# A change to a kernel

A Trainium2 kernel in Tile. Each change is traced through the code before it is run; then its result is given, and at the end why.

## The inputs

From the reference program:

~~~python
D_MODEL = 1024
BATCH = 1
SEQ = 1024
DEPTH = 2
GRID_W = 64
CTX_LEN = 256
HEAD = 64
D_RWKV = D_MODEL // 2
H_RWKV = D_RWKV // HEAD
D_CONV = D_MODEL // 4
D_FOUR = D_MODEL - D_RWKV - D_CONV
FOUR_GROUP = 64
G_FOUR = D_FOUR // FOUR_GROUP
LORA_W = 64
LORA_A = 64
LORA_G = 128
D_RWKV_IN = 3 * D_RWKV + 2 * LORA_W + 2 * LORA_A + LORA_G
RWKV_SPLITS = (D_RWKV, 2 * D_RWKV, 3 * D_RWKV, 3 * D_RWKV + LORA_W, 3 * D_RWKV + 2 * LORA_W,
               3 * D_RWKV + 2 * LORA_W + LORA_A, 3 * D_RWKV + 2 * LORA_W + 2 * LORA_A)
D_IN = D_RWKV_IN + 3 * D_CONV + D_FOUR
CONV_W = 3
N_GROUPS = 4
EXPERTS_PER_GROUP = 8
N_EXPERTS = N_GROUPS * EXPERTS_PER_GROUP
TOP_K = 2
D_EXPERT = D_MODEL // 2
MOE_BLOCK = 128
RMS_EPS = 1e-6
GN_EPS = 64e-5
kernel_name = "hybrid_rwkv7_shortconv_fourier_hmoe_dit"
_drawn_inputs = setup_inputs
def setup_inputs(seed: int = 0) -> dict:
    key = jax.random.key(seed)
    k = jax.random.split(key, 32)
    f32 = jnp.float32
    L, D = DEPTH, D_MODEL
    def nrm(i, shape, s):
        return jax.random.normal(k[i], shape, f32) * s
    return {
        "x": nrm(0, (BATCH, SEQ, D), 1.0),
        "c": nrm(1, (BATCH, D), 1.0),
        "ctx": nrm(2, (BATCH, CTX_LEN, D), 1.0),
        "c_ctx": nrm(3, (D,), 1.0),
        "ada_w": nrm(4, (L, D, 6 * D), 0.5 * D ** -0.5),
        "ada_b": nrm(5, (L, 6 * D), 0.02),
        "norm1_g": 1.0 + nrm(6, (L, D), 0.05),
        "norm2_g": 1.0 + nrm(7, (L, D), 0.05),
        "w_in": nrm(8, (L, D, D_IN), D ** -0.5),
        "mu_shift": jax.random.uniform(k[9], (L, D_RWKV_IN), f32),
        "decay_w0": jax.random.uniform(k[10], (L, 2, D_RWKV), f32, -6.0, -1.0),
        "decay_w2": nrm(11, (L, 2, LORA_W, D_RWKV), 0.5 * LORA_W ** -0.5),
        "iclr_a0": nrm(12, (L, 2, D_RWKV), 0.1),
        "iclr_a2": nrm(13, (L, 2, LORA_A, D_RWKV), 0.5 * LORA_A ** -0.5),
        "gate_g2": nrm(14, (L, LORA_G, D_RWKV), LORA_G ** -0.5),
        "k_k": 0.85 + nrm(15, (L, D_RWKV), 0.05),
        "k_a": 1.0 + nrm(16, (L, D_RWKV), 0.05),
        "r_k": nrm(17, (L, H_RWKV, HEAD), 0.1),
        "gn_w": 1.0 + nrm(18, (L, D_RWKV), 0.05),
        "gn_b": nrm(19, (L, D_RWKV), 0.02),
        "conv_w": nrm(20, (L, CONV_W, D_CONV), 0.5),
        "conv_gain": 1.0 + nrm(21, (L, D_CONV), 0.05),
        "four_gain": 1.0 + nrm(22, (L, D_FOUR), 0.05),
        "w_out": nrm(23, (L, D, D), D ** -0.5),
        "router_g_w": nrm(24, (L, D, N_GROUPS), D ** -0.5),
        "router_g_b": nrm(25, (L, N_GROUPS), 0.01),
        "router_e_w": nrm(26, (L, D, N_EXPERTS), D ** -0.5),
        "router_e_b": nrm(27, (L, N_EXPERTS), 0.01),
        "exp_gate": nrm(28, (L, N_EXPERTS, D, D_EXPERT), D ** -0.5),
        "exp_up": nrm(29, (L, N_EXPERTS, D, D_EXPERT), D ** -0.5),
        "exp_down": nrm(30, (L, N_EXPERTS, D_EXPERT, D), D_EXPERT ** -0.5),
        "final_g": 1.0 + nrm(31, (D,), 0.05),
    }
def setup_inputs(seed=0):
    import zlib
    import numpy as np
    out = dict(_drawn_inputs(seed))
    spreads = {}
    factors = {'decay_w2': 4.782,
     'iclr_a0': 5.141,
     'k_a': 2.698,
     'gn_w': 4.719,
     'gn_b': 7.865,
     'conv_gain': 3.537,
     'four_gain': 3.595,
     'router_g_b': 20.278,
     'router_e_b': 21.201,
     'norm2_g': 2.686}
    for name, (base, spread) in spreads.items():
        noise = np.random.default_rng([zlib.crc32(name.encode()), seed]).standard_normal(out[name].shape)
        drawn = base * np.exp(spread * noise) if base else spread * noise
        out[name] = __import__('jax').numpy.asarray(drawn.astype(out[name].dtype))
    for name, factor in factors.items():
        out[name] = (out[name] * factor).astype(out[name].dtype)
    return out
~~~

## The kernel

This version passes the check below. Parts that the changes do not touch are left out, as marked.

~~~python
# ... lines 1 to 6 stand in the diff
from concourse import mybir
F32 = mybir.dt.float32
F32R = mybir.dt.float32r
I32 = mybir.dt.int32
U32 = mybir.dt.uint32
AF = mybir.ActivationFunctionType
OP = mybir.AluOpType
AX = mybir.AxisListType
PSUM = bass.MemoryType.PSUM
DRAM = bass.MemoryType.DRAM
P = 128
D = 1024
L = 1024
LC = 256
T = L + LC
NT = T // P
KD = D // P
# ... lines 24 to 26 left out
NE = 32
FE = 512
C = 64
# ... lines 30 to 41 left out
NL, NH, NW, N2, NS = 14, 16, 9, 2, 14
HT, HC = T // 2, NCH // 2
# ... lines 44 to 47 left out
for _n, _w in (("g1", 8), ("mu", 15), ("w0", 8), ("a0", 8), ("kk", 4), ("ka", 4), ("rk", 4), ("gnw", 4),
# ... lines 49 to 51 left out
NV = _o
class Pace:
# ... lines 54 to 57 left out
    def go(self):
        if self.cost == self.HOLD:
            self.left = 0.0
            self.one(nullcontext())
    def start(self, stream):
        self.stream = stream
        self.cost = next(stream)
    def point(self, mm, weight):
        self.points.append((mm.ins, weight))
    def defer(self, n, fn):
        self.later.append([n, fn])
    def after(self):
        return self.tc.issue_after(self.last)
    def one(self, ctx):
# ... lines 72 to 78 left out
        while self.later and not self.open and (self.cost is None or self.later[0][0] <= 0):
            self.later.pop(0)[1]()
    def feed(self, n):
        points, self.points = self.points, []
        total = sum(w for _, w in points)
        for ins, w in points:
            self.left += w * n / total
            first = True
            while self.cost is not None and self.left > self.cost / 2:
                self.left -= self.cost
                self.one(self.tc.issue_after(ins) if first else nullcontext())
                first = False
    def free(self, n=1e9, until=None):
        while self.cost is not None and n > 0 and not (until and until()):
            n -= self.cost
            self.one(nullcontext())
class K:
    def __init__(self, tc, a):
        self.tc, self.nc, self.a = tc, tc.nc, a
    def vec(self, n, i=0, w=None):
# ... lines 99 to 105 stand in the diff
        return self.sb.tile(shape, dt, name="wk", bufs=NW)
    def st(self, shape, dt):
        self.nst = (self.nst + 1) % NS
# ... lines 109 to 114 stand in the diff
        (eng or nc.vector).tensor_tensor(lo, src, hi.bitcast(F32), op=OP.subtract)
    def consts(self, pool):
        nc, a = self.nc, self.a
        self.ident = pool.tile([P, P], F32, name="ident")
        nc.sync.dma_start(self.ident, a["ident"])
        self.res = pool.tile([P, 6], F32, name="res")
        nc.sync.dma_start(self.res, a["resmask"])
        self.ones = pool.tile([P, P], F32, name="ones")
# ... lines 123 to 131 left out
        self.io = pool.tile([P, P], F32, name="io")
        nc.sync.dma_start(self.io, a["iota"])
# ... lines 134 to 136 left out
        self.tid = pool.tile([P, 2, NT], F32, name="tid")
        nc.sync.dma_start(self.tid[:, 0], a["tokid"])
        nc.vector.tensor_scalar(self.tid[:, 1], self.tid[:, 0], float(T + 1), None, op0=OP.add)
        nc.vector.tensor_scalar(self.tid[:, 0], self.tid[:, 0], 1.0, None, op0=OP.add)
        self.iob = pool.tile([P, 8], F32, name="iob")
        nc.vector.tensor_scalar(self.iob, self.io[:, 0:8], -1000.0, None, op0=OP.add)
        self.cc = pool.tile([P, KD, 2], F32, name="cc")
        cr = pool.tile([P, KD, 2], F32, name="cr")
# ... lines 145 to 147 left out
    def ada(self, cols, wt, bt, ps, dst=None):
        nc, a = self.nc, self.a
        st = {}
        part = [slice(32 * q, 32 * q + 2) for q in range(2 * len(cols))]
        half = [(l, slice(c0 + q * 512, c0 + (q + 1) * 512)) for l, c0 in cols for q in range(2)]
        def loads(k):
            ws = []
            for l, c0 in cols:
                ws.append(wt())
                nc.sync.dma_start(ws[-1], a["ada_w"][l, k * P:(k + 1) * P, c0:c0 + 1024])
            if k == KD - 1:
# ... lines 159 to 161 left out
            return ws
        def work(k, ws):
            if k == 0:
                st["ps"] = ps()
            for q, p in enumerate(part):
                nc.tensor.matmul(st["ps"][p, :], self.cc[:, k, :], ws[q // 2][:, q % 2 * 512:q % 2 * 512 + 512],
                                 start=(k == 0), stop=(k == KD - 1))
            if k < KD - 1:
                return
            b = st["b"]
            for q, (p, (l, cs)) in enumerate(zip(part, half)):
                nc.vector.tensor_tensor(b[p, :], st["ps"][p, :], b[p, :], op=OP.add)
                if dst is None:
                    nc.sync.dma_start(self.mod[l][:, cs], b[p, :])
                    continue
                pt = ps()
                for j in range(4):
                    nc.tensor.matmul(pt[:, 2 * j:2 * j + 2], b[p, j * P:(j + 1) * P], self.ident[p, p], start=True,
                                     stop=True)
                nc.vector.tensor_copy(dst[:, 4 * q:4 * q + 4].rearrange("p q s -> p (q s)"), pt[:, :8])
        return [(lambda k=k: loads(k), lambda ws, k=k: work(k, ws)) for k in range(KD)]
    def norm_tile(self, xt, sp, n=D):
# ... lines 184 to 192 left out
    def begin(self, l):
        tc, nc = self.tc, self.nc
        self.hp = tc.alloc_tile_pool(name="hp", bufs=1, reuse_waits="tile")
        self.hh = self.hp.tile([P, KD, T], F32R, name="hh")
        self.hl_ = self.hp.tile([P, KD, T], F32R, name="hl")
        self.n1 = tc.alloc_tile_pool(name="n1", bufs=2, reuse_waits="tile")
        self.n1p = tc.alloc_tile_pool(name="n1p", bufs=2, space=PSUM, reuse_waits="tile")
        self.am = self.n1.tile([P, 8, 2], F32, name="am", bufs=1)
        self.vt = self.vts[l]
        self.pre = {}
    def begun(self):
        self.n1p.release()
        self.n1.release()
    def weights(self, l, j):
        hp = self.hp
        wr = hp.tile([P, KD, P], F32, name="wr")
        self.nc.sync.dma_start(wr, self.a["w_in"][l, j])
        wh = hp.tile([P, KD, P], F32R, name="wh", bufs=2)
        wl = hp.tile([P, KD, P], F32R, name="wl", bufs=2)
        self.split(wh, wl, wr)
# ... lines 213 to 218 left out
    def norm1(self, t0, xs):
        nc = self.nc
        n, w = len(xs), 1 if t0 < 2 else 0
        for k in range(KD):
            ps = self.n1p.tile([P, 512], F32, name="n1ps", bufs=4)
            for i, xn in enumerate(xs):
                nc.tensor.transpose(ps[:, i * P:(i + 1) * P], xn[:, k * P:(k + 1) * P], self.ident)
            hf = self.n1.tile([P, 512], F32, name="hf", bufs=3)
# ... lines 227 to 232 left out
            sl = slice(t0 * P, (t0 + n) * P)
            self.split(self.hh[:, k, sl], self.hl_[:, k, sl], hf[:, :n * P], nc.gpsimd if k % 4 == 3 else None)
    def start(self, x):
        nc, tc = self.nc, self.tc
        self.begin(0)
        wp = tc.alloc_tile_pool(name="ad", bufs=2, side="right", reuse_waits="tile")
        pp = tc.alloc_tile_pool(name="adp", bufs=1, space=PSUM, reuse_waits="tile")
        w_a = lambda: wp.tile([P, 1024], F32, name="w", bufs=10)
        p_a = lambda: pp.tile([P, 512], F32, name="ps", bufs=2)
        b_a = lambda: wp.tile([P, 512], F32, name="b", bufs=2)
        mc = self.ada([(0, 0), (0, D)], w_a, b_a, p_a, self.mc)
        xs = []
        for t in range(NT):
            xt = wp.tile([P, D], F32, name="xt", bufs=NT)
# ... lines 247 to 249 left out
            xs.append(xt)
# ... lines 251 to 256 left out
        for t0, n in ((0, 2), (2, 4), (6, 4)):
            self.norm1(t0, xs[t0:t0 + n])
        for p in (pp, wp):
            p.release()
        self.begun()
    def inproj(self, l, last):
        nc, tc, a = self.nc, self.tc, self.a
        t0_, ns = (2, 1) if last else (0, 2)
        tl = slice(t0_ * P, T)
        hh, hl = self.hh, self.hl_
        sp = tc.alloc_tile_pool(name="ip", bufs=1, reuse_waits="tile")
        un = tc.alloc_tile_pool(name="un", bufs=1, side="right", reuse_waits="tile")
        pp = tc.alloc_tile_pool(name="ipp", bufs=1, space=PSUM, reuse_waits="tile")
        qp = tc.alloc_tile_pool(name="ipq", bufs=1, space=PSUM, reuse_waits="tile")
        up = tc.alloc_tile_pool(name="unp", bufs=1, space=PSUM, side="right", reuse_waits="tile")
# ... lines 272 to 290 left out
        bk_ = [up, 2]
        def bank():
            return bk_[0].tile([P, 1024], F32, name="ps1", bufs=bk_[1])
        def project(j, use, ctx=True):
            wh, wl = self.pre.pop(j) if j in self.pre else self.weights(l, j)
# ... lines 296 to 317 left out
        def between():
# ... lines 319 to 321 left out
            if loaded:
                work, ws = loaded.pop(0)
# ... lines 324 to 333 left out
        def shifted(j, name, bufs=1, ctx=True):
# ... lines 335 to 352 left out
        def norms(p, k):
            sq = sp.tile([P, T], F32, name="v")
            nc.scalar.activation(sq, k, AF.Square, scale=self.vec("kk", p))
            def late():
                ps = qp.tile([P, 512], F32, name="pl")
# ... lines 358 to 368 left out
        def heads(p, hf, k, inv):
            kk = un.tile([P, HT], F32, name="kk", bufs=2)
# ... lines 371 to 375 left out
            nc.vector.scalar_tensor_tensor(kk, k[:, hf * HT:(hf + 1) * HT], self.vec("kk", p), ps[:, :HT],
                                           op0=OP.mult, op1=OP.mult)
# ... lines 378 to 380 left out
        def gates(p, hf, d, lw, la):
            t0 = hf * HT
# ... lines 383 to 401 left out
        def factors(p, hf, d, r, k, kk, g, kds):
# ... lines 403 to 413 left out
            lo, hi = slice(0, 64), slice(64, 128)
# ... lines 415 to 468 left out
        def inverse(u0, n, eng, new=None):
# ... lines 470 to 484 left out
            def finish():
                if new is None:
                    xt = un.tile([P, 32, 32], F32, name="zt")[:n]
                    nc.scalar.activation(xt, gt.rearrange("q i a -> q a i"), AF.Copy)
                    nc.sync.dma_start(self.diag(self.gD, j0, n), gt)
                else:
                    xs = [qp.tile([P, 512], F32, name=name)[:n].rearrange("q (a i) -> q a i", i=32)
                          for name in ("pq", "pl")]
                    for x, sl in zip(xs, (slice(0, 16), slice(16, 32))):
                        nc.scalar.activation(x, gt[:, :, sl].rearrange("q i a -> q a i"), AF.Copy)
                    nc.sync.dma_start(self.diag(self.gD, j0, n), gt)
                    xt = gt
                    for x, sl in zip(xs, (slice(0, 16), slice(16, 32))):
                        nc.scalar.activation(xt[:, sl], x, AF.Copy)
                nc.sync.dma_start(self.diag(self.xD, j0, n), xt)
            return finish
        def merge(u, new, bank="pq"):
# ... lines 502 to 505 left out
            ro = [(slice(64 * e, 64 * e + 32), slice(64 * e + 32, 64 * e + 64)) for e in range(2)]
            lo, hi = slice(0, 32), slice(32, 64)
# ... lines 508 to 531 left out
        def values(p):
            zo = yield from shifted(8 + p, "v")
            nc.sync.dma_start(self.vT[p], zo)
            def late():
                for t0 in range(0, NT, 4):
                    n = min(4, NT - t0)
                    ps = qp.tile([P, 512], F32, name="pl").rearrange("q (t e d) -> q t e d", e=2, d=C)
# ... lines 539 to 639 left out
        def stream():
# ... lines 641 to 654 left out
            cs_.append(sp.tile([P, T], F32, name="zs"))
# ... lines 656 to 672 left out
        for u, (p, hf, d) in enumerate(units):
# ... lines 674 to 680 left out
            if u % 2 == 0:
                kk, kds = heads(p, hf, rks[p][1], invs[p]), []
# ... lines 683 to 703 left out
        def beside():
# ... lines 705 to 716 left out
            bk_[:] = [tc.alloc_tile_pool(name="ips", bufs=1, space=PSUM, reuse_waits="tile"), 1]
# ... lines 718 to 724 left out
    def fourier2(self, last, sp, pp):
# ... lines 726 to 728 left out
        def first():
# ... lines 730 to 740 left out
        def finish(ps_u, v, m, n=2):
            d = sp.tile([P, 2, 256], F32, name="fd", bufs=2)
            if v is None:
                nc.scalar.activation(d[:m, :n].rearrange("q s c -> q (s c)"), ps_u, AF.Copy)
            else:
                nc.scalar.activation(d[:m, 1], ps_u, AF.Copy)
                nc.vector.tensor_tensor(d[:m, 0], d[:m, 1], v, op=OP.subtract)
                nc.vector.tensor_tensor(d[:m, 1], d[:m, 1], v, op=OP.add)
            sq = sp.tile([P, 256], F32, name="RH", bufs=2)
            ss = sp.tile([P, 2], F32, name="mean", bufs=2)
            for i in range(n):
                nc.scalar.activation(sq[:m], d[:m, i], AF.Square, accum_out=ss[:m, i:i + 1])
            r = sp.tile([P, 2], F32, name="var", bufs=2)
            nc.scalar.activation(r[:m, :n], ss[:m, :n], AF.Sqrt, bias=self.eps[:m, 0:1], scale=1.0 / 256)
            nc.vector.reciprocal(r[:m, :n], r[:m, :n])
            for i in range(n):
                nc.scalar.activation(d[:m, i], d[:m, i], AF.Copy, scale=r[:m, i:i + 1])
            return d
        def middle(_):
            alt, altr, xe = st["alt"], st["altr"], st["xe"]
            ps = pp.tile([P, 2, 256], F32, name="pl")
# ... lines 762 to 766 left out
            ps = pp.tile([P, 2, 256], F32, name="pm")
# ... lines 768 to 774 left out
        SEGS = ((LC, L, (0, 1, 2, 3), "dft_l"), (0, LC, (4,), "dft_c"))
# ... lines 776 to 780 left out
        def rows(s, lt, dt):
            s0, N, tiles, _ = SEGS[s]
            n = len(tiles)
            xe, altr, mid = st["xe"], st["altr"], st["mid"]
            ps = pp.tile([P, 2, 256], F32, name="pl")
# ... lines 786 to 795 left out
            pt = pp.tile([P, 2, 2, P], F32, name="pm")
# ... lines 797 to 800 left out
            lo = 1 if lt == 0 else 0
# ... lines 802 to 809 left out
            t0 = s0 + lt * P
# ... lines 811 to 833 left out
        return bass.AP(tensor=t.tensor, offset=t.offset + m * U_, ap=[[C, C], [U_, n], [1, C]])
    @staticmethod
    def diag(t, b, n):
        return bass.AP(tensor=t.tensor, offset=t.offset + b * Q, ap=[[Q, n], [C, 32], [1, 32]])
    def scan(self, l, last):
        nc, a = self.nc, self.a
        sp, pp = self.sc, self.scp
# ... lines 841 to 848 left out
        def load(d, n):
            hg = seq[d][n]
            ld = self.st
            RLs[d, n] = []
            for e in range(2):
                RL = ld([P, 2, 4, 2, C], F32)
                src = self.rlD[d][e].rearrange("(h s n) q p x -> h n q s (p x)", h=2, s=2)[hg // 5, hg % 5]
                nc.sync.dma_start(RL.rearrange("q s p c t -> q s (p c t)"), src)
                RLs[d, n].append(RL)
            values(d, n)
            AB = ld([P, 2, 4, 2, C], F32)
            nc.sync.dma_start(AB.rearrange("q s p c t -> q (s p c t)"), self.abD[d][hg].rearrange("q s p x -> q (s p x)"))
            ABs[d, n] = AB
            BT = ld([P, 2, 4, 2, C], F32)
            dma = nc.sync.dma_start(BT.rearrange("q c p e d -> q c (p e d)"),
                              self.btD[d][2 * hg:2 * hg + 2].rearrange("c q p x -> q c (p x)"))
            BTs[d, n] = BT
            self.last_load = dma.ins
        def order(d):
            return (1, 0) if d else (0, 1)
        def values(d, n):
            VS = self.st([P, 2, 2, 4, C], F32)
            VSs[d, n] = VS
            t0 = 2 * seq[d][n] * C
# ... lines 873 to 875 left out
        def step(d, n, i):
# ... lines 877 to 881 left out
            RS = pp.tile([P, 2, 4, C], F32, name="pR", bufs=2)
            YU = pp.tile([P, 2, 4, C], F32, name="pU", bufs=2)
# ... lines 884 to 903 left out
            nxt = (n, order(d)[1]) if i == 0 else (n + 1, order(d)[0]) if n < 9 else None
# ... lines 905 to 945 left out
    def reader(self, l):
        nc, a = self.nc, self.a
        sp, pp = self.sp, self.scp
# ... lines 949 to 1006 left out
    def weights_out(self, l):
        self.wo = []
        for k in range(KD):
            wr = self.ld([P, D], F32)
            self.nc.sync.dma_start(wr, self.a["w_out"][l, k * P:(k + 1) * P, :])
            wk = [self.hl([P, D], F32R) for _ in range(2)]
# ... lines 1013 to 1018 left out
    def outproj(self, l, last, xin, xmid, hx, readout, ots, route):
        nc, a = self.nc, self.a
        sp, pp = self.sp, self.pp
# ... lines 1022 to 1043 left out
        def transposed(src, k4, hT):
            pt = self.scp.tile([P, 4, P], F32, name="pU", bufs=2)
            for k in range(4):
                kk = k4 * 4 + k
                nc.tensor.transpose(pt[:, k, :], src[:, kk * P:(kk + 1) * P], self.ident)
            nc.scalar.activation(hT[:, k4 * 4:k4 * 4 + 4], pt, AF.Copy)
        def routing(hT):
            pr = pp.tile([P, 36], F32, name="pm")
            for k in range(KD):
                nc.tensor.matmul(pr, hT[:, k, :], rw[:, k, :], start=(k == 0), stop=(k == KD - 1))
            return pr
        def offset(md):
            hT = self.wk([P, KD, P], F32)
            for k4 in range(2):
                transposed(md[1], k4, hT)
            md[3] = sp.tile([P, 36], F32, name="lb", bufs=2)
            nc.vector.tensor_tensor(md[3], routing(hT), rb, op=OP.add)
        def project(t, ot, md, i, pair, near, at):
            tk = slice(t * P, (t + 1) * P)
            oo = [self.wk([P, KD, P], F32R) for _ in range(2)]
            self.split(oo[0], oo[1], ot, nc.gpsimd)
            xt = self.ld([P, D], F32)
            nc.sync.dma_start(xt, xin[tk, :])
            m = self.wk([P, D], F32)
            hT = self.wk([P, KD, P], F32)
            for n in range(2):
                fs = slice(n * 512, (n + 1) * 512)
                ps = pp.tile([P, 512], F32, name="pA", bufs=2)
                for k in range(KD):
                    for q, (o, w_) in enumerate(((0, 0), (0, 1), (1, 0))):
                        nc.tensor.matmul(ps, oo[o][:, k, :], w[k][w_][:, fs], start=(k == 0 and q == 0),
                                         stop=(k == KD - 1 and q == 2))
# ... lines 1076 to 1080 left out
                jobs.append([at[n], lambda n=n: transposed(m, n, hT)])
            nc.sync.dma_start(xmid[tk, :], xt)
            sq = h = self.ld([P, D], F32)
# ... lines 1084 to 1086 left out
            nc.scalar.activation(r, ss, AF.Sqrt, bias=self.eps[:, 0:1], scale=1.0 / D)
# ... lines 1088 to 1090 left out
            def logits():
# ... lines 1092 to 1094 left out
                if i == 1:
                    rt = route(pair, self.lgt)
                    next(rt)
                    jobs.append([R_AT[near][0], lambda: next(rt)])
                    jobs.append([R_AT[near][1], lambda: next(rt, None)])
            jobs.append([at[2], logits])
        pairs = self.pairs(last)
        w_a = lambda: self.xg()
        p_a = lambda: pp.tile([P, 512], F32, name="pl")
        adas = [] if last else self.ada([(l + 1, 0), (l + 1, D)], w_a, lambda: w_a()[:, :512], p_a, self.mc)
        md = None
        for j, pair in enumerate(pairs):
            if j == 0 or pairs[j - 1] == (0, 1):
                md = [*modulation(1 if pair == (0, 1) else 0), None]
                jobs.append([3, lambda md=md: offset(md)])
            for i, t in enumerate(pair):
# ... lines 1111 to 1116 left out
                project(t, ots.pop(t), md, i, pair, j == len(pairs) - 2, T_AT[i + 1 if pair == pairs[-1] else 0])
        while jobs:
            point()
    NOV = 18
    def router(self, last, R):
        nc, a = self.nc, self.a
        sp, pp = self.sp, self.pp
        V = nc.vector
        NOV = self.NOV
        def tl(shape, name, dt=F32, bufs=1):
            return self.sb.tile([P] + shape, dt, name="rt_" + name, bufs=bufs)
# ... lines 1128 to 1131 left out
        io, tri, iob = self.io, self.tri, self.iob
# ... lines 1133 to 1135 left out
        def onehot(vals, w, pre):
# ... lines 1137 to 1139 left out
            V.tensor_tensor(eq, vals, bc(mx, w), op=OP.is_equal)
# ... lines 1141 to 1144 left out
            V.tensor_tensor(eq, ib, bc(mn, w), op=OP.is_equal)
            return mx, eq
        def route(pair, lg):
# ... lines 1148 to 1163 left out
            for c, oh in enumerate((oh1, oh2)):
# ... lines 1165 to 1169 left out
            yield
            rk = pp.tile([P, n, 32], F32, name="pm")
# ... lines 1172 to 1179 left out
            rb_ = []
            for c in range(2):
                for i in range(n):
                    ro = tl([P], "ro", bufs=4)
                    V.tensor_scalar(ro, io, r[:, c, i], None, op0=OP.is_equal)
                    bo = tl([32], "bo", bufs=4)
                    V.tensor_scalar(bo, M[:, c, i], self.tid[:, c, pair[i]:pair[i] + 1], None, op0=OP.mult)
                    rb_.append((ro, bo))
            yield
            pid = pp.tile([P, 32], F32, name="pm")
            for i, (ro, bo) in enumerate(rb_):
                nc.tensor.matmul(pid, ro, bo, start=(i == 0), stop=(i == 3))
            V.tensor_tensor(ids, ids, pid, op=OP.add)
# ... lines 1193 to 1200 left out
            for i, t in enumerate(pair):
                V.tensor_copy(R["gate"][:, t, 0:1], den[:, i])
                V.tensor_tensor(R["gate"][:, t, 1:2], den[:, i], ed[:, i], op=OP.mult)
            for c in range(2):
                t2 = tl([n, 32], "t2", bufs=2)
                V.tensor_tensor(t2, M[:, c], io[:, None, 0:32].to_broadcast([P, n, 32]), op=OP.mult)
                e = tl([n, 1], "e", bufs=2)
                V.tensor_reduce(e, t2, AX.X, OP.add)
                for i, t in enumerate(pair):
                    V.tensor_copy(ea[:, c, t], e[:, i])
                    V.tensor_copy(ra[:, c, t], r[:, c, i])
        def rows(dst_g, dst_s, val, w):
            z = tl([w], "z")
            V.tensor_scalar(z, val, 0.0, 1e6, op0=OP.is_equal, op1=OP.mult)
            s = tl([w], "s")
            V.tensor_scalar(s, val, float(T), float(-T), op0=OP.is_gt, op1=OP.mult)
            V.scalar_tensor_tensor(z, z, -1.0, val, op0=OP.add, op1=OP.add)
            V.tensor_tensor(dst_g, z, s, op=OP.add)
            V.tensor_copy(dst_s, z)
        def primary():
            rows(R["gat"][:, 0:NE], R["sca"][:, 0:NE], ids, 32)
# ... lines 1222 to 1231 stand in the diff
            V.tensor_tensor(c9, cnt[:, :, None].to_broadcast([P, 32, 9]), thr[:, None, :].to_broadcast([P, 32, 9]),
                            op=OP.is_gt)
            ov = tl([32], "ov")
            V.tensor_reduce(ov, c9, AX.X, OP.add)
            oe = tl([32], "oe")
            on = tl([32], "on")
            V.memset(on, 1.0)
            V.tensor_tensor_scan(oe, on, ov, 0.0, op0=OP.mult, op1=OP.add)
            os_ = tl([32], "os")
            V.tensor_tensor(os_, oe, ov, op=OP.subtract)
            V.tensor_copy(R["nov"], oe[0:1, 31:32])
            xq = tl([NOV, 32], "xq")
            V.tensor_tensor(xq, oe[:, None, :].to_broadcast([P, NOV, 32]),
                            io[:, 0:NOV, None].to_broadcast([P, NOV, 32]), op=OP.is_le)
            xs = tl([NOV], "xs")
# ... lines 1247 to 1253 stand in the diff
                V.tensor_tensor(b9, r.to_broadcast([P, m, 9]), thr[:, None, :].to_broadcast([P, m, 9]), op=OP.is_ge)
                b = tl([m, 1], "b")
                V.tensor_reduce(b, b9, AX.X, OP.add)
                eq = tl([m, 32], "eq")
                V.tensor_tensor(eq, e.to_broadcast([P, m, 32]), io[:, None, 0:32].to_broadcast([P, m, 32]), op=OP.is_equal)
                V.tensor_tensor(eq, eq, os_[:, None, :].to_broadcast([P, m, 32]), op=OP.mult)
                o = tl([m, 1], "o")
                V.tensor_reduce(o, eq, AX.X, OP.add)
                V.tensor_tensor(o, o, b, op=OP.add)
# ... lines 1263 to 1277 stand in the diff
        nc, tc, a = self.nc, self.tc, self.a
        sp, pp = self.sp, self.pp
# ... lines 1280 to 1325 stand in the diff
                    for i, (xi, wi) in enumerate(PASS):
                        nc.tensor.matmul(o, x.xT[xi][:, kk, :], w[wi][:, k, :], start=(kk == 0 and i == 0),
                                         stop=(kk == KD - 1 and i == 2))
        def act(x):
            x.s = self.sb.tile([P, 512], F32, name="s2", bufs=N2)
# ... lines 1331 to 1374 stand in the diff
            ex = nc.values_load(R["ovx"][0:1, bass.ds(i, 1)], min_val=0, max_val=NE - 1)
            ix = []
            for n in ("gat", "sca"):
                idx = sp.tile([P, 1], I32, name="idx" + n, bufs=1)
# ... lines 1379 to 1391 stand in the diff
        self.nc.sync.dma_start(xt, xmid[t * P:(t + 1) * P, :])
        return xt
    def combine(self, l, last, xmid, yb, R, xout, xts):
        nc, a = self.nc, self.a
        sp, sb = self.n1, self.sb
        rw_ = {}
        if not last:
            self.scales()
        def row(src):
            r = self.xg()
            nc.sync.dma_start(r, src[None, :].to_broadcast([P, D]))
            return r
        fg = row(a["final_g"]) if last else None
        xs, t0 = [], 2 if last else 0
        for t in range(2 if last else 0, NT):
            w = 1 if t < 2 else 0
            if w not in rw_:
                rw_[w] = row(self.mod[l][w, 5 * D:6 * D])
# ... lines 1410 to 1412 left out
            tk = slice(t * P, (t + 1) * P)
            xt = xts.pop(0) if xts else self.residual(xmid, t)
            y0 = sp.tile([P, D], F32, name="y0", bufs=5)
            nc.sync.dma_start(y0, yb[t * P:(t + 1) * P, :])
            y1 = sp.tile([P, D], F32, name="y1", bufs=3)
            nc.sync.dma_start(y1, yb[T + t * P:T + (t + 1) * P, :])
            nc.scalar.activation(y0, y0, AF.Copy, scale=R["gate"][:, t, 0:1])
# ... lines 1420 to 1425 left out
            nc.scalar.activation(r, ss, AF.Sqrt, bias=self.eps[:, 0:1], scale=1.0 / D)
            nc.vector.reciprocal(r, r)
            if last:
                nc.vector.scalar_tensor_tensor(xt, xt, r, fg, op0=OP.mult, op1=OP.mult)
                nc.sync.dma_start(xout[(t - 2) * P:(t - 1) * P, :], xt)
                continue
            nc.sync.dma_start(xout[tk, :], xt)
            nc.vector.tensor_scalar(y0, xt, r, None, op0=OP.mult)
            xs.append(y0)
            if t % 2:
                self.norm1(t0, xs)
                t0, xs = t + 1, []
def dft(n, scale):
    k = np.arange(n)
    ang = 2 * np.pi * ((k[:, None] * k[None, :]) % n) / n
    return (np.cos(ang) * scale), (np.sin(ang) * scale)
def host(inputs):
    f = lambda v: np.ascontiguousarray(np.asarray(v), dtype=np.float32)
    I = {k: np.asarray(v) for k, v in inputs.items()}
    A = {}
    A['x0'] = f(np.concatenate([I['ctx'][0], I['x'][0]], 0))
    A['cc'] = f(np.stack([I['c'][0], I['c_ctx']], -1).reshape(8, 128, 2).transpose(1, 0, 2))
    A['ada_w'] = f(I['ada_w']); A['ada_b'] = f(I['ada_b'])
    A['w_in'] = f(I['w_in'].reshape(2, 8, 128, 23, 128).transpose(0, 3, 2, 1, 4))
    cols = []
    def col(v):
        cols.append(v.reshape(2, -1, 128).transpose(0, 2, 1))
    col(I['norm1_g']); col(I['mu_shift']); col(I['decay_w0'].reshape(2, -1)); col(I['iclr_a0'].reshape(2, -1))
    col(I['k_k']); col(I['k_a']); col(I['r_k'].reshape(2, -1)); col(I['gn_w']); col(I['gn_b'])
    col(I['conv_w'].reshape(2, -1)); col(I['conv_gain']); col(I['four_gain']); col(I['norm2_g'])
    col(I['ada_b'])
    A['vecs'] = f(np.concatenate(cols, -1))
    p = np.arange(128)
    rm = np.zeros((128, 6), np.float32)
    for j in range(4): rm[:, j] = p % 4 == j
    for j in range(2): rm[:, 4 + j] = p % 2 == j
    A['resmask'] = rm
    A['ident'] = np.eye(128, dtype=np.float32)
    c, s = dft(64, 1.0)
    z = np.zeros((64, 64))
    A['dft_ch'] = f(np.concatenate([np.block([[c, z], [z, c]]), np.block([[s, z], [z, s]])], 1))
    for n, nm in ((1024, 'dft_l'), (256, 'dft_c')):
        c, s = dft(n, 1 / np.sqrt(n * 64))
        m = np.stack([c, s])[:, :n // 2, :n // 2]
        k = n // 256
        A[nm] = f(m.reshape(2, k, 128, k, 128).transpose(3, 2, 0, 1, 4))
    alt = (1.0 - 2.0 * (np.arange(128) % 2))[:, None] / np.sqrt(np.array([1024.0, 256.0]) * 64)[None, :]
    A['alt_c'] = f(alt)
    A['alt_r'] = f(alt.T[None])
    return A
def host2(A, inputs):
    f = lambda v: np.ascontiguousarray(np.asarray(v), dtype=np.float32)
    I = {k: np.asarray(v) for k, v in inputs.items()}
    A['decay_w2'] = f(I['decay_w2'].reshape(2, 128, 512)); A['iclr_a2'] = f(I['iclr_a2'].reshape(2, 128, 512)); A['gate_g2'] = f(I['gate_g2'])
    i = np.arange(64)
    s, t = i[:, None], i[None, :]
    m = np.zeros((128, 2, 2, 128), np.float32)
    ab = -1.0 * (s < t)
    for d in range(2):
        if d == 0: rb, ak, rk = s <= t, s < t, s <= t
        else: rb, ak, rk = s + t <= 63, s + t > 63, s >= t
        m[0:64, d, 0] = np.concatenate([ab, rb], 1); m[64:, d, 0] = np.concatenate([ak, rk], 1)
        m[0:64, d, 1] = np.concatenate([ak, rk], 1); m[64:, d, 1] = np.concatenate([ab, rb], 1)
    A['amask'] = m
    return A
def host3(A, inputs):
    f = lambda v: np.ascontiguousarray(np.asarray(v), dtype=np.float32)
    I = {k: np.asarray(v) for k, v in inputs.items()}
    A['w_out'] = f(I['w_out'])
    rw = np.concatenate([I['router_g_w'], I['router_e_w']], -1)
    A['router_w'] = f(rw.reshape(2, 8, 128, 36).transpose(0, 2, 1, 3))
    A['router_b'] = f(np.concatenate([I['router_g_b'], I['router_e_b']], -1))
    A['norm2_g'] = f(I['norm2_g']); A['final_g'] = f(I['final_g'])
    A['iota'] = f(np.broadcast_to(np.arange(128), (128, 128)))
# ... lines 1500 to 1506 stand in the diff
    k = K(tc, a)
    dp = tc.alloc_tile_pool(name="scratch", bufs=1, space=DRAM)
    def dram(name, shape):
        return dp.tile(shape, F32, name=name)
    k.mod = [dram(f"mod{l}", [2, 6 * D]) for l in range(DEPTH)]
    k.rlD = [[dram(f"rlD{d}{e}", [NCH, P, 4, 2 * C]) for e in range(2)] for d in range(2)]
    k.abD = [dram(f"abD{d}", [NCH // 2, P, 2, 4, 2 * C]) for d in range(2)]
# ... lines 1514 to 1518 left out
    k.oT = dram("oT", [KD, P, T])
# ... lines 1520 to 1524 left out
    xs = [a["x0"], dram("x1", [T, D])]
    xmid, hx = dram("xmid", [T, D]), dram("hx", [T, D])
    yb = dram("yb", [2 * T, D])
    cp = tc.alloc_tile_pool(name="const", bufs=1)
    k.consts(cp)
    vts = []
    for l in range(DEPTH):
        vts.append(cp.tile([P, NV], F32, name=f"vt{l}"))
        nc.sync.dma_start(vts[l], a["vecs"][l])
    nb = NE + k.NOV
    k.vts = vts
    R = {"gate": cp.tile([P, NT, 2], F32, name="gate"), "gat": cp.tile([P, nb], I32, name="gat"),
         "sca": cp.tile([P, nb], I32, name="sca"), "nov": cp.tile([1, 1], I32, name="nov"),
         "ovx": cp.tile([1, k.NOV], I32, name="ovx")}
    k.start(xs[0])
    for l in range(DEPTH):
        last = l == DEPTH - 1
        beside = k.inproj(l, last)
        k.sc = tc.alloc_tile_pool(name="sc", bufs=2, side="right", reuse_waits="tile")
        k.scp = tc.alloc_tile_pool(name="scp", bufs=1, space=PSUM, side="right", reuse_waits="tile")
        fill = None
        for step, _ in enumerate(k.scan(l, last)):
            if fill is None:
# ... lines 1548 to 1553 stand in the diff
                wout, ots, early, begun = k.weights_out(l), {}, [], step
            b = step - begun
            if F_AT[0] * b // F_AT[1] > F_AT[0] * (b - 1) // F_AT[1]:
                next(fill, None)
            next(wout, None)
            if step >= E_AT[0]:
                if not early:
                    early = [(t, readout(t, True)) for t in k.pairs(last)[0]]
                    plan = [0, 1] + [None] * E_AT[1] + [0, 1]
                if plan:
                    i = plan.pop(0)
                    if i is not None:
                        with tc.issue_after(k.last_load):
                            next(early[i][1])
        assert fill is not None
        for g in (fill, wout):
            for _ in g:
                pass
        for t, g in early or [(t, readout(t)) for t in k.pairs(last)[0]]:
            ots[t] = k.whole(g)
        k.sc.release()
        k.sb = tc.alloc_tile_pool(name="v", bufs=2, side="right", reuse_waits="tile")
        route, primary, finish = k.router(last, R)
# ... lines 1577 to 1585 stand in the diff
        else:
            k.begin(l + 1)
        k.combine(l, last, xmid, yb, R, out if last else xs[1], xts)
        if last:
            k.n1.release()
        else:
            k.begun()
        k.sb.release()
    cp.release()
    dp.release()
def kernel(**inputs):
    from concourse.bass_utils import run_bass_kernel_spmd
    A = host3(host2(host(inputs), inputs), inputs)
    nc = bacc.Bacc("TRN2", target_bir_lowering=False, num_devices=1)
    arrays, args = {}, {}
    for n, v in A.items():
        arrays[f"in_{n}"] = v
        args[n] = nc.dram_tensor(f"in_{n}", v.shape, mybir.dt.from_np(v.dtype), kind="ExternalInput").ap()
    out = nc.dram_tensor("out_y", (L, D), F32, kind="ExternalOutput").ap()
# ... lines 1605 to 1607 left out
    return np.asarray(r.results[0]["out_y"]).reshape(1, L, D)
~~~

## The check

Each version is built for the chip and then run in the instruction-level simulator with its race detector on. The run must end, and the outputs must be finite and agree with the reference within bounds. A version can fail by a data race, a semaphore race, a deadlock, NaN or inf, wrong values, a read of memory that it has not written, or a refusal by the build. The simulator fills memory that was never written with NaN and refuses most reads of bytes that still belong to an earlier tile. Tile gives a tile its slot at its first write; tiles of one tag take their slots in the order in which the code first writes them, while other ready work may be reordered; a deadlock over slots is found when the kernel is built.

## Change 1, to the kernel above

~~~diff
--- before.py
+++ after.py
@@ -1,6 +1,6 @@
 import math
 import numpy as np
-from contextlib import nullcontext
+from contextlib import contextmanager, nullcontext
 import concourse.bass as bass
 import concourse.tile as tile
 import concourse.bacc as bacc
@@ -99,7 +99,9 @@
         o, ww = VOFF[n]
         return self.vt[:, o + i:o + i + (w or 1)]
     def ld(self, shape, dt):
-        return self.sp.tile(shape, dt, name="ld", bufs=NL)
+        return self.lp.tile(shape, dt, name="ld", bufs=NL)
+    def ld2(self):
+        return self.lp.tile([P, 2 * D], F32, name="ld2", bufs=NL // 2)
     def hl(self, shape, dt):
         return self.sp.tile(shape, dt, name="hl", bufs=NH)
     def wk(self, shape, dt):
@@ -109,6 +111,23 @@
         return self.sc.tile(shape, dt, name=f"st{self.nst}", bufs=1)
     def xg(self):
         return self.sb.tile([P, D], F32, name="xg", bufs=3)
+    @contextmanager
+    def in_order(self):
+        tc = self.tc
+        cur = self.nc.cur_bb
+        traced = cur.bb.instructions
+        first = traced[-1]
+        yield
+        assert self.nc.cur_bb is cur
+        start = next(k for k in reversed(range(len(traced))) if traced[k] is first) + 1
+        before = {}
+        for i in traced[start:]:
+            if i.engine == mybir.EngineType.SP:
+                continue
+            if i.engine in before:
+                tc.add_manual_dep(i, before[i.engine], mybir.DependencyInfo(mybir.DependencyClass.NoSync,
+                                                                            mybir.DependencyReason.DATA), reason="in_order")
+            before[i.engine] = i.name
     def split(self, hi, lo, src, eng=None):
         nc = self.nc
         nc.scalar.activation(hi, src, AF.Copy)
@@ -1222,10 +1241,12 @@
         def finish():
             t0 = 2 if last else 0
             m = NT - t0
+            yield
             ct = pp.tile([P, 32], F32, name="pl")
             nc.tensor.matmul(ct, self.ones, S, start=True, stop=True)
             cnt = tl([32], "cnt")
             V.tensor_copy(cnt, ct)
+            yield
             thr = tl([9], "thr")
             V.tensor_scalar(thr, io[:, 1:10], 128.0, None, op0=OP.mult)
             c9 = tl([32, 9], "c9")
@@ -1247,7 +1268,10 @@
             V.tensor_reduce(xs, xq, AX.X, OP.add)
             V.tensor_scalar(xs, xs, 31.0, None, op0=OP.min)
             V.tensor_copy(R["ovx"], xs[0:1, :])
-            pid = pp.tile([P, NOV], F32, name="pl")
+            val = tl([NOV], "val")
+            V.memset(val, 0.0)
+            yield
+            yield
             for c in range(2):
                 r, e = ra[:, c, t0:], ea[:, c, t0:]
                 b9 = tl([m, 9], "b9")
@@ -1263,15 +1287,21 @@
                 V.tensor_tensor(o, o, b9[:, :, 0:1], op=OP.mult)
                 V.tensor_scalar(o, o, -1.0, None, op0=OP.add)
                 V.scalar_tensor_tensor(b, b, -128.0, r, op0=OP.mult, op1=OP.add)
-                for i in range(m):
-                    ro = tl([P], "ro", bufs=4)
-                    V.tensor_scalar(ro, io, b[:, i], None, op0=OP.is_equal)
-                    bo = tl([32], "bo", bufs=4)
-                    V.tensor_scalar(bo[:, :NOV], io[:, 0:NOV], o[:, i], self.tid[:, c, t0 + i:t0 + i + 1],
-                                    op0=OP.is_equal, op1=OP.mult)
-                    nc.tensor.matmul(pid, ro, bo[:, :NOV], start=(c == 0 and i == 0), stop=(c == 1 and i == m - 1))
-            val = tl([NOV], "val")
-            V.tensor_copy(val, pid)
+                for i0 in range(0, m, 2):
+                    rb_ = []
+                    for i in (i0, i0 + 1):
+                        ro = tl([P], "ro", bufs=4)
+                        V.tensor_scalar(ro, io, b[:, i], None, op0=OP.is_equal)
+                        bo = tl([32], "bo", bufs=4)
+                        V.tensor_scalar(bo[:, :NOV], io[:, 0:NOV], o[:, i], self.tid[:, c, t0 + i:t0 + i + 1],
+                                        op0=OP.is_equal, op1=OP.mult)
+                        rb_.append((ro, bo))
+                    yield
+                    pid = pp.tile([P, NOV], F32, name="pl")
+                    for i, (ro, bo) in enumerate(rb_):
+                        nc.tensor.matmul(pid, ro, bo[:, :NOV], start=i == 0, stop=i == 1)
+                    V.tensor_tensor(val, val, pid, op=OP.add)
+                    yield
             rows(R["gat"][:, NE:], R["sca"][:, NE:], val, NOV)
         return route, primary, finish
     def experts(self, l, hx, yb, R, finish, xmid, t0):
@@ -1280,46 +1310,42 @@
         xgs = [self.xg() for _ in range(3)]
         for xg in xgs:
             nc.gpsimd.memset(xg, 0.0)
-        PIECES = [("exp_gate", 2), ("exp_up", 2)] * 4 + [("exp_down", 1)] * 4
         class Expert:
             pass
-        def load(x):
-            e = x.e
-            for i, (name, kh) in enumerate(PIECES):
-                src = a[name][l, e] if isinstance(e, int) else a[name][l, bass.ds(e, 1)].rearrange("o d f -> (o d) f")
-                h = i // 2 if i < 8 else i - 8
-                w = self.ld([P, kh, src.shape[1]], F32)
-                nc.sync.dma_start(w, src.rearrange("(k q) f -> q k f", q=P)[:, h * kh:(h + 1) * kh, :])
-                x.ws.append(w)
-                yield
-        def expert(e, gat, sca, xg, nxt=None):
+        def expert(e, gat, sca, xg):
             x = Expert()
-            x.e, x.xg, x.sca, x.nxt, x.ws, x.head = e, xg, sca, nxt, [], False
-            x.load = load(x)
+            x.e, x.xg, x.sca, x.w, x.cut = e, xg, sca, {}, {}
             nc.gpsimd.indirect_dma_start(out=xg, out_offset=None, in_=hx,
                                          in_offset=bass.IndirectOffsetOnAxis(ap=gat, axis=0),
                                          bounds_check=T - 1, oob_is_err=False)
             return x
-        def cut(x, i):
-            w = x.ws[i]
-            hi, lo = (self.hl(list(w.shape), F32R) for _ in range(2))
-            self.split(hi, lo, w, nc.gpsimd if i in (3, 9) or x.head and i < 8 else None)
-            if x.nxt is not None:
-                next(x.nxt.load)
-            return hi, lo
-        def turn(x):
-            x.xT = [self.wk([P, KD, P], F32R) for _ in range(2)]
-            for k4 in range(2):
-                pt = pp.tile([P, 4, P], F32, name=("pm", "pl")[k4])
-                for k in range(4):
-                    kk = k4 * 4 + k
-                    nc.tensor.transpose(pt[:, k, :], x.xg[:, kk * P:(kk + 1) * P], self.ident)
-                self.split(x.xT[0][:, k4 * 4:k4 * 4 + 4], x.xT[1][:, k4 * 4:k4 * 4 + 4], pt)
-            x.g = self.scp.tile([P, 512], F32, name="pR", bufs=2)
-            x.u = self.scp.tile([P, 512], F32, name="pU", bufs=2)
+        def load(x, i):
+            e = x.e
+            name, h = ("exp_gu", i) if i < 4 else ("exp_dn", i - 4)
+            src = a[name][l, e, h] if isinstance(e, int) else a[name][l, bass.ds(e, 1), h].rearrange("o q f -> (o q) f")
+            w = self.ld2()
+            nc.sync.dma_start(w, src)
+            x.w[i] = w.rearrange("q (g k f) -> q g k f", g=2, k=2 if i < 4 else 1)
+        def cut(x, *pieces, pool=None):
+            for i in pieces:
+                w = x.w[i // 2][:, i % 2]
+                hi, lo = (self.hl(list(w.shape), F32R) for _ in range(2))
+                self.split(hi, lo, w, nc.gpsimd if i == pool else None)
+                x.cut[i] = hi, lo
+        def turn(x, k4):
+            if k4 == 0:
+                x.xT = [self.wk([P, KD, P], F32R) for _ in range(2)]
+            pt = pp.tile([P, 4, P], F32, name=("pl", "pm")[k4])
+            for k in range(4):
+                kk = k4 * 4 + k
+                nc.tensor.transpose(pt[:, k, :], x.xg[:, kk * P:(kk + 1) * P], self.ident)
+            self.split(x.xT[0][:, k4 * 4:k4 * 4 + 4], x.xT[1][:, k4 * 4:k4 * 4 + 4], pt)
         PASS = ((0, 0), (0, 1), (1, 0))
         def up(x, h):
-            gw, uw = cut(x, 2 * h), cut(x, 2 * h + 1)
+            if h == 0:
+                x.g = self.scp.tile([P, 512], F32, name="pR", bufs=2)
+                x.u = self.scp.tile([P, 512], F32, name="pU", bufs=2)
+            gw, uw = x.cut.pop(2 * h), x.cut.pop(2 * h + 1)
             for k in range(2):
                 kk = 2 * h + k
                 for o, w in ((x.g, gw), (x.u, uw)):
@@ -1331,44 +1357,97 @@
             nc.scalar.activation(x.s, x.g, AF.Sigmoid)
             nc.vector.tensor_tensor(x.s, x.s, x.g, op=OP.mult)
             nc.vector.tensor_tensor(x.s, x.s, x.u, op=OP.mult)
+        def turned(x):
+            pt = pp.tile([P, 4, P], F32, name="pm")
+            x.h = self.wk([P, 2, 4, P], F32R)
+            for f2 in (slice(0, 2), slice(2, 4)):
+                for f in range(f2.start, f2.stop):
+                    nc.tensor.transpose(pt[:, f, :], x.s[:, f * P:(f + 1) * P], self.ident)
+                self.split(x.h[:, 0, f2], x.h[:, 1, f2], pt[:, f2])
         def down(x):
-            pt = pp.tile([P, 4, P], F32, name="pm")
+            x.y = [pp.tile([P, 512], F32, name="pA", bufs=2) for _ in range(2)]
             for f in range(4):
-                nc.tensor.transpose(pt[:, f, :], x.s[:, f * P:(f + 1) * P], self.ident)
-            h = self.wk([P, 2, 4, P], F32R)
-            self.split(h[:, 0], h[:, 1], pt)
-            y = [pp.tile([P, 512], F32, name="pA", bufs=2) for _ in range(2)]
-            for f in range(4):
-                dw = cut(x, 8 + f)
+                dw = x.cut.pop(8 + f)
                 for i, (hi_, wi) in enumerate(PASS):
                     for n in range(2):
-                        nc.tensor.matmul(y[n], h[:, hi_, f, :], dw[wi][:, 0, n * 512:(n + 1) * 512],
+                        nc.tensor.matmul(x.y[n], x.h[:, hi_, f, :], dw[wi][:, 0, n * 512:(n + 1) * 512],
                                          start=(f == 0 and i == 0), stop=(f == 3 and i == 2))
+        def out(x):
             o = self.wk([P, D], F32)
             for n in range(2):
-                nc.scalar.activation(o[:, n * 512:(n + 1) * 512], y[n], AF.Copy)
+                nc.scalar.activation(o[:, n * 512:(n + 1) * 512], x.y[n], AF.Copy)
             nc.gpsimd.indirect_dma_start(out=yb, out_offset=bass.IndirectOffsetOnAxis(ap=x.sca, axis=0), in_=o,
                                          in_offset=None, bounds_check=2 * T - 1, oob_is_err=False)
         def slot(e):
             return expert(e, R["gat"][:, e:e + 1], R["sca"][:, e:e + 1], xgs[e % 3])
-        x = slot(0)
-        for _ in x.load:
-            pass
-        x.nxt, x.head = slot(1), True
-        turn(x)
-        up(x, 0)
+        order = [(0, i) for i in range(4)]
         for e in range(NE):
-            for h in range(1, 4):
-                up(x, h)
-            act(x)
-            if x.nxt is not None:
-                turn(x.nxt)
-                x.nxt.nxt = slot(e + 2) if e + 2 < NE else None
-                up(x.nxt, 0)
-            down(x)
-            x = x.nxt
-            if e == 2:
-                finish()
+            order += [(e + 1, 0)] * (e + 1 < NE) + [(e, 4), (e, 5)] + [(e + 1, i) for i in (1, 2, 3)] * (e + 1 < NE)
+        asked = iter(order)
+        xs = {}
+        def ask():
+            e, i = next(asked, (None, None))
+            if e is not None:
+                load(xs[e], i)
+        late = finish()
+        with self.in_order():
+            for e in range(3):
+                xs[e] = slot(e)
+            for _ in range(NL // 2):
+                ask()
+            x = xs[0]
+            for h in range(3):
+                cut(x, 2 * h, 2 * h + 1)
+                ask()
+            turn(x, 0)
+            turn(x, 1)
+            turn(xs[1], 0)
+            up(x, 0)
+            cut(x, 6, 7)
+            ask()
+            cut(xs[1], 0)
+            for e in range(NE):
+                x, n1, n2 = xs[e], xs.get(e + 1), xs.get(e + 2)
+                if e:
+                    out(xs.pop(e - 1))
+                if e + 3 < NE:
+                    xs[e + 3] = slot(e + 3)
+                if n1:
+                    cut(n1, 1)
+                    ask()
+                if e >= 2:
+                    next(late, None)
+                up(x, 1)
+                cut(x, 8)
+                if n1:
+                    turn(n1, 1)
+                cut(x, 9)
+                ask()
+                up(x, 2)
+                cut(x, 10, 11)
+                ask()
+                up(x, 3)
+                if e >= 2:
+                    next(late, None)
+                act(x)
+                if n1:
+                    up(n1, 0)
+                    cut(n1, 2, 3, pool=3)
+                    ask()
+                turned(x)
+                if n2:
+                    turn(n2, 0)
+                down(x)
+                if n1:
+                    cut(n1, 4, 5)
+                    ask()
+                    cut(n1, 6, 7)
+                    ask()
+                if n2:
+                    cut(n2, 0)
+            for _ in late:
+                pass
+            out(x)
         xts = [self.residual(xmid, t) for t in range(t0, t0 + 4)]
         nov = nc.values_load(R["nov"], min_val=0, max_val=self.NOV)
         with tc.For_i(0, nov, 1) as i:
@@ -1379,13 +1458,18 @@
                 nc.vector.tensor_copy(idx, R[n][:, bass.ds(i + NE, 1)])
                 ix.append(idx)
             x = expert(ex, ix[0], ix[1], xgs[0])
-            for _ in x.load:
-                pass
-            turn(x)
+            for i in range(6):
+                load(x, i)
+            turn(x, 0)
+            turn(x, 1)
             for h in range(4):
+                cut(x, 2 * h, 2 * h + 1)
                 up(x, h)
             act(x)
+            turned(x)
+            cut(x, 8, 9, 10, 11)
             down(x)
+            out(x)
         return xts
     def residual(self, xmid, t):
         xt = self.wk([P, D], F32)
@@ -1500,7 +1584,9 @@
     i = np.arange(128)
     A['tri'] = f(i[:, None] < i[None, :])
     A['tokid'] = f(np.arange(10)[None, :] * 128 + i[:, None])
-    for n in ('exp_gate', 'exp_up', 'exp_down'): A[n] = f(I[n])
+    gu = np.stack([I['exp_gate'], I['exp_up']], 2).reshape(2, 32, 2, 4, 2, 128, 512)
+    A['exp_gu'] = f(gu.transpose(0, 1, 3, 5, 2, 4, 6).reshape(2, 32, 4, 128, 2048))
+    A['exp_dn'] = f(I['exp_down'].reshape(2, 32, 2, 2, 128, 1024).transpose(0, 1, 2, 4, 3, 5).reshape(2, 32, 2, 128, 2048))
     return A
 def trace(tc, a, out):
     nc = tc.nc
@@ -1548,6 +1634,7 @@
                 if next(beside, True) is None:
                     continue
                 k.sp = tc.alloc_tile_pool(name="w", bufs=2, reuse_waits="tile")
+                k.lp = tc.alloc_tile_pool(name="ldp", bufs=1, reuse_waits="tile")
                 k.pp = tc.alloc_tile_pool(name="wp", bufs=1, space=PSUM, reuse_waits="tile")
                 readout = k.reader(l)
                 fill = k.fill(k.fourier2(last, k.sp, k.pp))
@@ -1577,9 +1664,12 @@
         with tc.issue_after(k.last_load):
             k.outproj(l, last, xs[l], xmid, hx, readout, ots, route)
         primary()
+        k.lp.release()
+        k.lp = tc.alloc_tile_pool(name="lde", bufs=1, reuse_waits="tile")
         xts = k.experts(l, hx, yb, R, finish, xmid, 2 if last else 0)
         k.scp.release()
         k.pp.release()
+        k.lp.release()
         k.sp.release()
         if last:
             k.n1 = tc.alloc_tile_pool(name="n1", bufs=2, reuse_waits="tile")
~~~

### Trace

1. Hunks in order.
   - Import of `contextmanager`.
   - `ld` moves from pool `sp` to pool `lp`. New `ld2` is [P, 2048] F32, 8 KiB per partition, 7 slots.
   - `in_order` adds NoSync edges between successive instructions of each engine except SP.
   - `finish` becomes a generator. `ct` and the `pid` tiles use PSUM tag `pl`, and `val` accumulates in SBUF.
   - `experts` is rewritten: `load`, `cut`, `turn`, `up`, `act`, `turned`, `down`, `out`, on tags `ld2`, `hl`, `wk`, `xg`, `pl`, `pm`, `pA`, `pR`, `pU`.
   - The overflow loop is re-sequenced.
   - The host packs `exp_gu` and `exp_dn`.
   - `lp` is allocated after `sp`, released and re-allocated before `experts`, and released before `sp`.

2. Host layout. Is the packed weight the old weight? `np.stack(..., 2)` gives (2,32,2,1024,512). The reshape names the axes l,e,g,h,k,q,f with row = 256h+128k+q. Transpose (0,1,3,5,2,4,6) gives l,e,h,q,g,k,f, and [128,2048] holds g·1024+k·512+f. `load` views it as `(g k f)` with g=2, k=2. Piece i takes `x.w[i // 2][:, i % 2]`, so 2h is gate and 2h+1 is up, [P,2,512], and `kk = 2*h + k` matches the row block. For down, 512 = (h,g,q) and piece 8+2h+g is row block 2h+g; `x.cut.pop(8 + f)` uses f=2h+g. `dw[wi][:, 0, ...]` fits [P,1,1024]. The layout agrees.

3. `ld2` slots. The order is (0,0),(0,1),(0,2),(0,3),(1,0),(0,4),(0,5),(1,1),(1,2),(1,3),(2,0),(1,4),(1,5),(2,1),... Seven asks fill the slots. In the prologue the cuts of 0/1, 2/3 and 4/5 finish tiles (0,0), (0,1), (0,2), each before its ask: (1,1),(1,2),(1,3). After 6/7 comes (2,0). In trip e=0, `cut(n1, 1)` ends (1,0), then (1,4); 8,9 end (0,4), then (1,5); 10,11, then (2,1); n1's 2,3, then (2,2); 4,5, then (2,3); 6,7, then (3,0). That last ask needs `xs[3]`, which `slot(e + 3)` put there at the top of the trip. There are six asks and six finished tiles per trip. At e=31 `asked` is exhausted and `ask` does nothing. Every load precedes its cut in the code, and no load needs a later cut.

4. `hl`, 16 slots, two per piece. After the prologue: pieces 2..7 of x and 0 of n1, 14 slots. Trip: `cut(n1,1)` 16; `up(x,1)` 12; 8 and 9 back to 16; `up(x,2)` 12; 10, 11 make 16; `up(x,3)` 12; `up(n1,0)` 8; n1's 2,3 make 12; `down` leaves 4; n1's 4..7 make 12; n2's 0 makes 14. The state is periodic. Under strict rotation, eight pieces back from x8 is x2 (used by `up(x,1)`), from n2 it is x6 (`up(x,3)`), from n4 it is n0 (`up(n1,0)`), from n6 it is x8 (`down`). Each last reader is earlier in the code.

5. `wk`, 9 slots. At most xT of n1 and n2 (4), `x.h` 1 and one `o`, plus x's two xT before they die: at most 8. [P,2,4,P] is 4 KiB, as before. In the overflow loop there are 4 residuals, 2 xT, h and o, giving 8. `s2` has two slots and `act` fills one per trip, read by `turned` in the same trip.

6. `xg`. Does `slot(e + 3)` overwrite rows still needed? It writes `xgs[e % 3]`. Expert e's second `turn` ran in trip e-1 (or the prologue), so both reads are earlier and ordered by tile tracking. Rows out of bounds keep finite earlier data because of the `memset`, and the scatter drops them.

7. PSUM. `pA` 2, `pl` 1, `pm` 1, `pR` 2, `pU` 2 make 8 banks, unchanged. `pl` is held by `turn(.,0)`, `ct` or `pid`, and each is read out before the next yield or tile. `pm` alternates between `turn(n1,1)` and `turned(x)`, each read at once. `pA` of expert e-1 is read by `out` at the top of trip e, before `down(x)` writes new ones. `pR`/`pU` of n1 come after `act(x)`, with two slots.
   `turned` writes half a bank, reads it, and writes the other half. Is that a bank conflict? The Trainium skill's PSUM page demands ordering by bank × quadrant; the accesses are all in one tile, where Tile serializes pairs of engines on a bank. `start` clearing bits leaves the data, and each half is read only after its own transposes.

8. `up` at kk. `up(n1,0)` and `up(x,1)` read kk 0..3, made by `turn(.,0)`; `up(x,2)` reads 4,5 made by `turn(n1,1)` in the trip before, or in the prologue for e=0. Keys 0 and 1 of n1 are cut in the previous trip (or prologue) and at the trip's top. Key 3 goes to Pool with SBUF operands, legal for it. At e=30 `n2` is None and at e=31 `n1` is None; every use is guarded.

9. `finish`. m is 10 or 8, so `(i0, i0 + 1)` never overruns. `val` is zeroed before the first add. Each `pid` has a start on its first matmul and stop on its second; the add takes one PSUM input. `ro`/`bo` have 4 slots and two are live across a yield. `b`, `o`, `thr`, `os_` survive the yields, since their `rt_` tags are next written only at c=1, after the last use. Yields total 1+1+2+20=24; trips 2..31 give 60 pulls, and the tail loop drains any rest. `R["nov"]` and the columns from NE on are therefore written before `values_load` and the overflow loop. Token ids sum as small integers, so regrouping changes nothing.

10. `in_order`. Does an edge point backwards? `tc.add_manual_dep(i, before[i.engine], ...)` goes from the later instruction to the earlier name, the same direction as `issue_after`'s edge. All edges agree with code order, and steps 3 to 7 show code order needs no later release, so no cycle arises. SP is left free, and after the first seven its loads wait for slots that earlier cuts free. The block holds no `If`, `For_i` or `values_load`, which supports the `cur_bb` assertion. That `traced` grows in place rests on the builder, which no printed line settles.

11. Pools. `lp` sits directly above `sp` on the left; `sb` and `sc` are on the right, `pp` in PSUM. Releasing `lp`, allocating `lde`, then releasing `lp` before `sp` keeps stack order. 14·4 KiB equals 7·8 KiB, so the space does not grow. `hx` and `xmid` DMAs read `ld` tiles before the release, and `reuse_waits="tile"` carries those waits. `weights_out` results live in `hl`, which stays. Hidden lines might hold an `ld` tile past the release, but outproj's jobs are drained by `while jobs`.

12. Overflow loop: six `ld2` loads of 7, at most 16 `hl`, cuts before each `up` and `down`, then `out`. The dynamic source has shape [1,128,2048] and folds to [128,2048].

13. Weighing. No data, slot or bank fault is found. The riskiest new access is the gather of `slot(e + 3)` into the reused `xgs`, closed by `turn(n1, 1)` in the preceding trip; next is the `traced` list in `in_order`. The forecast is a pass.

Verdict before the run: it passes the check (chance of passing: 85 in 100).

### Result

The version passed the check. It also gave the right result on a Trainium2 chip.

## Why change 1 passed

A near version deadlocked:

~~~text
DeadlockException: Deadlock detected!
Tile xg_16646 (needed by I-16647, InstDMACopy from kernel.py::1486) is waiting for a slot of tag 'xg' (without tag= or offset=, a tile's tag is its name) of pool 'v' (bufs=3); all of that tag's slots are held by xg_10618, xg_10619, xg_10620.
Tile pl_11194 (needed by I-11195, InstMatmult from kernel.py::1341) is waiting for a slot of tag 'pl' (without tag= or offset=, a tile's tag is its name) of pool 'wp' (bufs=1); all of that tag's slots are held by pl_11152.
[cut]
~~~

From that version to this one:

~~~diff
--- before.py
+++ after.py
@@ -1245,7 +1245,7 @@
             ct = pp.tile([P, 32], F32, name="pl")
             nc.tensor.matmul(ct, self.ones, S, start=True, stop=True)
-            yield
             cnt = tl([32], "cnt")
             V.tensor_copy(cnt, ct)
+            yield
             thr = tl([9], "thr")
             V.tensor_scalar(thr, io[:, 1:10], 128.0, None, op0=OP.mult)
~~~

The place most easily broken is the single-slot PSUM tag `pl`, shared by `ct`, `pid` and `turn(.,0)`, while `in_order` pins every engine but SP to code order. In trip e=2 the second `next(late, None)` issues the `ct` matmul. Here `V.tensor_copy(cnt, ct)` follows at once, before `yield`, so the only reader of `ct` precedes `turn(n2, 0)` on Vector and the slot can be freed.

The near version yields between matmul and copy. The trip then traces `turn(n2, 0)`, whose `pt` needs the `pl` slot. Its split puts a Vector subtract ahead of the copy, which is traced only at the next pull, in trip 3. `pt` waits for the release of `ct`, the release waits for the copy, the copy waits, through the chain of NoSync edges on Vector, for the subtract, and the subtract reads `pt`. The message shows one `pl` tile waiting (needed by an InstMatmult) and the slot held by pl_11152. Counted from the diff, line 1341 is the transpose in `turn`, so the waiting tile is its `pt`; the holder is `ct`, the `pl` tile traced just before it. The `xg` line is likely a consequence: a later `xg` tile waits for the three held by the experts, which never finish.

The deciding rule comes from the code (one `pl` slot plus the order edges), and the message confirms it. The `pid` pairs keep it too: matmuls and `V.tensor_tensor(val, val, pid, op=OP.add)` stand between the same two yields.

The trace in hindsight. The forecast was right. Step 7 decided it: `ct` and `pid` are "read out before the next yield or tile", which is exactly what the near version breaks. Recounted: 8 PSUM banks, 16 `hl` slots at peak and 14 at the trip boundary, six asks per trip, 24 yields at m=10, 60 pulls. No step's conclusion is false, but a reason in step 9 is wrong for two tiles: in the printed lines only `b` and `o` have tags that are written again at c=1, while `thr` and `os_` are not rewritten there at all and are still read at c=1. Step 13 ranked the `xgs` gather as riskiest and did not join `pl` with the Vector edges of step 10, where the near version fails. The pass alone does not settle the doubt in step 10 about `traced`, since an empty slice would add no edges and could pass too; the near version's deadlock, which needs the Vector edges, shows that the list grew in place. The pass settles the doubt in step 11 about left-out holders of `ld` tiles, as far as the check goes.

To carry over. When a generator's work is interleaved into code whose engine order is pinned, check at every `yield` that no tile of a single-slot tag shared with that code is still unread, because the next tile of that tag may put its own reader ahead of the release.
